# A change to a kernel

A Trainium2 kernel in Tile. Each change is traced through the code before it is run; then its result is given, and at the end why.

## The inputs

From the reference program:

~~~python
D_MODEL = 1024
BATCH = 1
SEQ = 128
DEPTH = 1
DEC_BATCH = 1
DEC_SEQ = 512
PAST_LEN = 256
GRID_W = 64
D_MIX = D_MODEL
D_A = D_MIX // 2
D_B = D_MIX - D_A
H_A = 4
H_B = 4
DV_A = D_A // H_A
DK_A = DV_A // 2
DV_B = D_B // H_B
DK_B = DV_B // 2
R_ALPHA = 16
TAU_GLA = 16.0
CONV_K = 3
CHUNK = 64
D_FF = 4 * D_MODEL
EPS = 1e-6
SPLIT_SIZES = (H_A * DK_A, H_A * DK_A, D_A, D_A, 2 * R_ALPHA,
               H_B * DK_B, H_B * DK_B, D_B, D_B, 4 * H_B)
D_IN = sum(SPLIT_SIZES)
kernel_name = "hybrid_gla_mlstm_diffusion_step"
_drawn_inputs = setup_inputs
def setup_inputs(seed: int = 0) -> dict:
    key = jax.random.key(seed)
    ks = jax.random.split(key, 24)
    f32 = jnp.float32
    def nrm(k, shape, scale):
        return jax.random.normal(k, shape, f32) * scale
    gate_offset = jnp.array([0.0, 3.0, 0.0, 3.0], f32)[None, :, None]
    return {
        "x_prompt": nrm(ks[0], (BATCH, SEQ, D_MODEL), 1.0),
        "x_sample": nrm(ks[1], (DEC_BATCH, DEC_SEQ, D_MODEL), 1.0),
        "c": nrm(ks[2], (DEC_BATCH, D_MODEL), 1.0),
        "state_gla": nrm(ks[3], (DEC_BATCH, DEPTH, 2, H_A, DK_A, DV_A), 0.5),
        "state_mlstm_C": nrm(ks[4], (DEC_BATCH, DEPTH, 2, H_B, DK_B, DV_B), 0.5),
        "state_mlstm_n": jnp.abs(nrm(ks[5], (DEC_BATCH, DEPTH, 2, H_B, DK_B), 0.5)),
        "state_mlstm_m": nrm(ks[6], (DEC_BATCH, DEPTH, 2, H_B), 0.5),
        "c_ctx": nrm(ks[7], (D_MODEL,), 1.0),
        "w_ada": nrm(ks[8], (DEPTH, D_MODEL, 6 * D_MODEL), 0.5 * D_MODEL ** -0.5),
        "b_ada": nrm(ks[9], (DEPTH, 6 * D_MODEL), 0.02),
        "norm1_w": 1.0 + nrm(ks[10], (DEPTH, D_MODEL), 0.02),
        "norm2_w": 1.0 + nrm(ks[11], (DEPTH, D_MODEL), 0.02),
        "w_in": nrm(ks[12], (DEPTH, D_MODEL, D_IN), D_MODEL ** -0.5),
        "w_alpha2": nrm(ks[13], (DEPTH, 2, R_ALPHA, H_A * DK_A), R_ALPHA ** -0.5),
        "b_alpha": nrm(ks[14], (DEPTH, 2, H_A * DK_A), 0.1),
        "b_mgate": gate_offset + nrm(ks[15], (DEPTH, 4, H_B), 0.1),
        "conv_w": nrm(ks[16], (DEPTH, CONV_K, CONV_K, 2 * H_B * DK_B), 1.0 / CONV_K),
        "gnorm_a_w": 1.0 + nrm(ks[17], (DEPTH, D_A), 0.02),
        "gnorm_b_w": 1.0 + nrm(ks[18], (DEPTH, D_B), 0.02),
        "w_out": nrm(ks[19], (DEPTH, D_MIX, D_MODEL), D_MIX ** -0.5),
        "w_ff1": nrm(ks[20], (DEPTH, D_MODEL, D_FF), D_MODEL ** -0.5),
        "w_ff2": nrm(ks[21], (DEPTH, D_FF, D_MODEL), D_FF ** -0.5),
        "final_norm_w": 1.0 + nrm(ks[22], (D_MODEL,), 0.02),
    }
def setup_inputs(seed=0):
    import zlib
    import numpy as np
    out = dict(_drawn_inputs(seed))
    spreads = {}
    factors = {'state_gla': 8.0,
     'state_mlstm_C': 8.0,
     'state_mlstm_n': 21.42,
     'state_mlstm_m': 8.0,
     'norm2_w': 6.131,
     'gnorm_a_w': 32.727,
     'gnorm_b_w': 40.258,
     'final_norm_w': 8.044}
    for name, (base, spread) in spreads.items():
        noise = np.random.default_rng([zlib.crc32(name.encode()), seed]).standard_normal(out[name].shape)
        drawn = base * np.exp(spread * noise) if base else spread * noise
        out[name] = __import__('jax').numpy.asarray(drawn.astype(out[name].dtype))
    for name, factor in factors.items():
        out[name] = (out[name] * factor).astype(out[name].dtype)
    return out
~~~

## The kernel

This version passes the check below. Parts that the changes do not touch are left out, as marked.

~~~python
from contextlib import ExitStack
import numpy as np
import concourse.bacc as bacc
import concourse.bass as bass
import concourse.tile as tile
from concourse import mybir
from concourse._compat import with_exitstack
from concourse.bass_utils import run_bass_kernel_spmd
F32 = mybir.dt.float32
F32R = mybir.dt.float32r
BF16 = mybir.dt.bfloat16
U8 = mybir.dt.uint8
AF = mybir.ActivationFunctionType
ALU = mybir.AluOpType
PSUM = bass.MemoryType.PSUM
P = 128
D = 1024
NT = 5
T = NT * P
KT = D // P
EPS = 1e-6
SPANS = ((0, 384), (384, 640))
HALF = 320
HE = HALF + 2
CONDS = ((0, 0, P), (1, P, T))
GW = 64
AHEAD = 2
ROWS = 8
NEG = -1.0e30
MAIN_SET = "natural_log_exp_and_others"
CB_COND, CB_N1, CB_N2, CB_BAL, CB_CONV, CB_GN, CB_BIG, CB_BFG, CB_M0, CB_BA, CB_FN, CB_SC, CB_W = 0, 256, 264, 272, 276, 312, 320, 321, 322, 323, 371, 379, 381
KB_ID, KB_LM, KB_W = 0, 128, 320
def const_blob():
    k = np.zeros((P, KB_W), np.float32)
    k[:, KB_ID:KB_ID + P] = np.eye(P)
    s32 = (np.arange(P) % 32)[:, None]
    t32 = np.arange(32)[None, :]
    for i, m in enumerate((1, 2, 4, 8, 16)):
        k[:, KB_LM + 32 * i:KB_LM + 32 * (i + 1)] = (s32 // (2 * m) == t32 // (2 * m)) & (s32 // m != t32 // m)
    k[:, KB_LM + 160:KB_LM + 192] = s32 == t32
    return k
@with_exitstack
def hybrid_step(ctx: ExitStack, tc: tile.TileContext, I, O):
# ... lines 44 to 46 left out
    tt = dve.tensor_tensor
    stt = dve.scalar_tensor_tensor
    mm = nc.tensor.matmul
    dramp = ctx.enter_context(tc.tile_pool(name="dramp", bufs=1, space=bass.MemoryType.DRAM))
    const = ctx.enter_context(tc.tile_pool(name="const", bufs=1))
    hp = ctx.enter_context(tc.tile_pool(name="hp", bufs=1))
    stp = ctx.enter_context(tc.tile_pool(name="stp", bufs=2))
    whp = ctx.enter_context(tc.tile_pool(name="whp", bufs=3))
    wlp = ctx.enter_context(tc.tile_pool(name="wlp", bufs=3))
    sm = ctx.enter_context(tc.tile_pool(name="sm", bufs=4))
    pm = ctx.enter_context(tc.tile_pool(name="pm", bufs=3, space=PSUM))
    pxx = ExitStack()
    pools = {"px": pxx.enter_context(tc.tile_pool(name="pxs", bufs=3, space=PSUM, reuse_waits="tile"))}
    def bank(name):
        return pm.tile([P, 512], F32, tag="mm", name=name)
    def xbank(name):
        return pools["px"].tile([P, 512], F32, tag="mx", name=name)
    order = mybir.DependencyInfo(mybir.DependencyClass.NoSync, mybir.DependencyReason.DATA)
    tables = {"set": None, "users": []}
    def behind(late, early):
        tc.add_manual_dep(late, early.name, order, reason="issue order")
    def act(out, in_, func, **kw):
        ins = nc.scalar.activation(out, in_, func, **kw)
        if func in (AF.Exp, AF.Ln, AF.Silu, AF.Sigmoid):
            behind(ins.ins, tables["set"])
            tables["users"].append(ins.ins)
        return ins
    def act_set(name):
        ins = nc.scalar.preload_act_table_set(name).ins
        for u in tables["users"]:
            behind(ins, u)
        tables["set"], tables["users"] = ins, []
    def load(out, src):
        tc.keep_in_program_order(nc.sync.dma_start(out=out, in_=src))
    act_set("silu_and_others")
    cb = const.tile([P, CB_W], F32, name="cb")
    kb = const.tile([P, KB_W], F32, name="kb")
    ident = kb[:, KB_ID:KB_ID + P]
    def split_l(dst, src, hi, eng=None):
        return (eng or dve).tensor_tensor(out=dst, in0=src, in1=hi.bitcast(F32), op=ALU.subtract)
    wpools = [(whp, wlp)]
# ... lines 88 to 94 left out
    def fetch():
        src, scale = todo.pop(0)
        st = stp.tile([P, 1024], F32, tag="st", name="st")
# ... lines 98 to 100 left out
        wh = hp_.tile([P, 1024], F32R, tag="wh", name="wh")
        wl = lp_.tile([P, 1024], F32R, tag="wl", name="wl")
# ... lines 103 to 113 left out
    def weights():
        with tc.high_priority():
            while todo and len(ready) <= AHEAD:
                fetch()
        return ready.pop(0)
    def three(out, ah, al, bh, bl, start, stop, skip=False):
        mm(out, lhsT=ah, rhs=bh, start=start, stop=False, skip_group_check=skip)
        mm(out, lhsT=ah, rhs=bl, start=False, stop=False, skip_group_check=skip)
        mm(out, lhsT=al, rhs=bh, start=False, stop=stop, skip_group_check=skip)
    def rstd(ss, n, width, name):
        v = sm.tile([P, width], F32, tag="rs_v%d" % width, name=name + "_v")
        ts(out=v, in0=ss, scalar1=1.0 / n, scalar2=EPS, op0=ALU.mult, op1=ALU.add)
        r = sm.tile([P, width], F32, tag="rs_r%d" % width, name=name + "_r")
        act(r, v, AF.Ln)
        act(r, r, AF.Exp, scale=-0.5)
        t = sm.tile([P, width], F32, tag="rs_t%d" % width, name=name + "_t")
        tt(out=t, in0=r, in1=r, op=ALU.mult)
        stt(out=t, in0=t, scalar=-0.5, in1=v, op0=ALU.mult, op1=ALU.mult)
        stt(out=r, in0=t, scalar=1.5, in1=r, op0=ALU.add, op1=ALU.mult)
        return r
    def sum_mm(ps, parts, lo, hi, start=True, stop=True):
        for i, a in enumerate(parts):
            mm(ps[:, 0:hi - lo], lhsT=ones, rhs=a[:, lo:hi], start=start and i == 0, stop=stop and i == len(parts) - 1)
    def rstd_all(ps, r, v, t, lo, hi):
        n = hi - lo
        s = slice(lo, hi)
        act(r[:, s], ps[:, 0:n], AF.Ln, scale=1.0 / D, bias=eps)
        ts(out=v[:, s], in0=ps[:, 0:n], scalar1=1.0 / D, scalar2=EPS, op0=ALU.mult, op1=ALU.add)
        act(r[:, s], r[:, s], AF.Exp, scale=-0.5)
        tt(out=t[:, s], in0=r[:, s], in1=r[:, s], op=ALU.mult)
        stt(out=t[:, s], in0=t[:, s], scalar=-0.5, in1=v[:, s], op0=ALU.mult, op1=ALU.mult)
        stt(out=r[:, s], in0=t[:, s], scalar=1.5, in1=r[:, s], op0=ALU.add, op1=ALU.mult)
    eps = const.tile([P, 1], F32, name="eps")
    nc.gpsimd.memset(eps, EPS)
    ones = const.tile([P, P], F32, name="ones")
    nc.gpsimd.memset(ones, 1.0)
    twos = const.tile([P, 32], F32, name="twos")
    nc.gpsimd.memset(twos, 2.0)
    wz = const.tile([P, 512], BF16, name="wz")
    nc.gpsimd.memset(wz, 0.0)
    hH = hp.tile([P, KT, T + 2], F32R, name="hH")
    hL = hp.tile([P, KT, T + 2], F32R, name="hL")
    AB = const.tile([P, 6, KT, 2], F32, name="AB")
    SH1, SC1, G1, SH2, SC2, G2 = range(6)
    sc = const.tile([P, KT, 32], F32, name="sc")
    su = ExitStack()
    sup = su.enter_context(tc.tile_pool(name="sup", bufs=1, reuse_waits="tile"))
    wx = sup.tile([P, KT, 48], F32, name="wx")
    xT = sup.tile([P, KT, T], F32, name="xT")
# ... lines 163 to 168 left out
    wal0 = sup.tile([96, 512], F32, name="wal0")
    wal = const.tile([96, 512], F32R, name="wal")
# ... lines 171 to 173 left out
    b1c = const.tile([P, 2, KT], F32, name="b1c")
# ... lines 175 to 177 left out
    for k in range(KT):
        jk = sup.tile([P, T], F32, tag="jk", bufs=4, name="jk")
# ... lines 180 to 183 left out
    r1 = sup.tile([P, T], F32, name="r1")
    v1 = sup.tile([P, T], F32, name="v1")
    sqt = sup.tile([P, T], F32, name="sqt")
    def modulate(src, k):
        tmp = sup.tile([P, T], F32, tag="mt", bufs=2, name="mt")
        for cnd, lo, hi in CONDS:
            a, b = AB[:, SC1, k, cnd:cnd + 1], AB[:, SH1, k, cnd:cnd + 1]
            stt(out=tmp[:, lo:hi], in0=src[:, lo:hi], scalar=a, in1=r1[:, lo:hi], op0=ALU.mult, op1=ALU.mult)
            act(hH[:, k, lo:hi], tmp[:, lo:hi], AF.Identity, bias=b)
            stt(out=hL[:, k, lo:hi], in0=tmp[:, lo:hi], scalar=b, in1=hH[:, k, lo:hi].bitcast(F32),
                op0=ALU.add, op1=ALU.subtract)
    def ada_mm(pa, rnd, sts, n=512):
        m = 1024 // n
        for i in range(4):
            mm(pa[32 * i:32 * i + 32, 0:n], lhsT=sc[:, 4 * rnd + i, :],
               rhs=sts[i // m][:, n * (i % m):n * (i % m) + n], start=(rnd == 0), stop=(rnd == 1))
# ... lines 200 to 202 left out
        pt = xbank("adat")
# ... lines 204 to 209 left out
            def bc(ap):
                return ap[:, k].unsqueeze(2).to_broadcast([P, n, 2])
# ... lines 212 to 219 left out
    def feat_banks(name):
        a, b, c_ = bank(name + "a"), bank(name + "b"), bank(name + "c")
        return ((a[:, 0:384], c_[:, 0:256]), (b[:, 0:384], c_[:, 256:512]))
    def feat_flags(k, f, hf):
        return k == 0 and (hf == 0 or f == 0), k == KT - 1 and (hf == 0 or f == 1)
    wxs = sup.tile([P, KT, 112], F32R, name="wxs")
    nc.gpsimd.memset(wxs.bitcast(F32), 0.0)
    b0 = feat_banks("b0")
    bx = [pools["px"].tile([P, 512], F32, tag="bx%d" % i, bufs=1, name="bx%d" % i) for i in range(2)]
    w0 = []
    def ada_first(k):
        sts = []
        for r in range(2):
            st = sup.tile([P, 1024], F32, tag="sta", bufs=8, name="sta")
# ... lines 234 to 239 left out
        if k % 2 == 0:
            q = k // 2
            st0 = sup.tile([P, 512], F32, tag="st0", bufs=2, name="st0")
            s = slice(512 * (q % 2), 512 * (q % 2) + 512)
            load(st0, I["win0"][0, q // 2, :, s])
            if q % 2 == 0:
                w0.append((whp.tile([P, 1024], F32R, tag="wh", name="wh0"),
                           wlp.tile([P, 1024], F32R, tag="wl", name="wl0")))
# ... lines 248 to 253 left out
    def ada_first_cols(k, pa):
        ada_cols(pa, ((SH1, k, 1), (SC1, k, 1)), sup.tile([P, 256], F32, tag="mr", bufs=2, name="mr"))
    def first_mm(k):
        wh0, wl0 = w0[k // 4]
        for i, (w, h) in enumerate(((wh0, hH), (wl0, hH), (wh0, hL))):
            for f in range(2):
                o = (k % 4) * 256 + f * P
                for hf, (lo, hi) in enumerate(SPANS):
                    first, last = feat_flags(k, f, hf)
                    mm(b0[f][hf], lhsT=w[:, o:o + P], rhs=h[:, k, lo:hi], start=first and i == 0, stop=last and i == 2)
    def keep_warm(n):
        for i in range(n):
            mm(bx[0], lhsT=wz[:, 0:P], rhs=wz, start=True, stop=True)
    def extra_mm(k):
        for hf, (lo, hi) in enumerate(SPANS):
            for hl in (0, 1) if k == 0 else (1, 0):
                m = 48 if hl else 112
                mm(bx[hf][0:m, 0:hi - lo], lhsT=wxs[:, k, 0:m], rhs=(hH, hL)[hl][:, k, lo:hi],
                   start=k == 0 and not hl, stop=k == KT - 1 and not hl)
# ... lines 273 to 278 left out
        for hf, (lo, hi) in enumerate(SPANS):
            rstd_all(sps[hf], r1, v1, sqt, lo, hi)
        pas = {}
        def ada_next(*ks):
            for k in ks:
                if k < KT:
                    pas[k] = ada_first(k)
# ... lines 286 to 304 left out
    def evac_qk(pair, p, both=False):
        for f in range(2):
            for hf, (lo, hi) in enumerate(SPANS):
                o, w = zqk[:, p, 1 - f, lo:hi], 0.125 if f == 0 else 1.0
                if both and hf == 1:
                    ts(out=o, in0=pair[f][hf], scalar1=w, scalar2=None, op0=ALU.mult)
                else:
                    act(o, pair[f][hf], AF.Copy, scale=w)
# ... lines 313 to 318 left out
    keep = keep_st.enter_context(tc.tile_pool(name="keep", bufs=1, side="right", reuse_waits="tile"))
    big = mix.enter_context(tc.tile_pool(name="big", bufs=1, reuse_waits="tile"))
    t2p = mix.enter_context(tc.tile_pool(name="t2p", bufs=8, reuse_waits="tile"))
    def t2(name, n=512, dt=F32):
        return t2p.tile([P, n], dt, tag="t2", name=name)
    zqk = keep.tile([P, 2, 2, T], F32, tag="P1", name="zqk")
    igT = big.tile([P, T], F32, tag="igT", name="igT")
    lfT = big.tile([P, T], F32, tag="lfT", name="lfT")
    for t_ in (igT, lfT):
        nc.gpsimd.memset(t_, 0.0)
    gr = big.tile([48, T], F32, tag="gr", name="gr")
    ras = big.tile([96, T], F32R, tag="E", bufs=3, name="ras")
    for hf, (lo, hi) in enumerate(SPANS):
        n = hi - lo
        act(gr[:, lo:hi], bx[hf][64:112, 0:n], AF.Copy)
        tt(out=gr[:, lo:hi], in0=bx[hf][0:48, 0:n], in1=gr[:, lo:hi], op=ALU.add)
# ... lines 335 to 340 left out
    pools["px"] = pxx.enter_context(tc.tile_pool(name="px", bufs=4, space=PSUM, reuse_waits="tile"))
    pools["ada"] = pxx.enter_context(tc.tile_pool(name="pada", bufs=1, space=PSUM, reuse_waits="tile"))
# ... lines 343 to 345 left out
    def ada_steps():
        for b in range(4):
            pa = pools["ada"].tile([P, 512], F32, tag="ada", name="ada2")
            for rnd in range(2):
                with tc.high_priority():
                    sts = []
                    for kk in range(2):
                        st = stp.tile([P, 1024], F32, tag="sta", name="sta2")
# ... lines 354 to 361 left out
    def h_part(k, lo, hi):
        return hH[:, k, lo:hi], hL[:, k, lo:hi]
# ... lines 364 to 395 left out
    def proj_tok(dst, mixin=False, halves=(0, 1)):
        for hf in halves:
            proj_half("pt",
                      lambda c, n, a: act(dst[:, c:c + n, 256 * hf:256 * hf + 256], a, AF.Copy), mixin)
    rm = big.tile([P, T], F32, tag="rm", name="rm")
    nc.gpsimd.memset(rm, 1.0)
    nc.gpsimd.memset(rm.rearrange("p (c t) -> p c t", t=P)[:, :, 0:1], 0.0)
    lmask = const.tile([P, 6, 32], U8, name="lmask")
    dve.tensor_copy(lmask, kb[:, KB_LM:KB_LM + 192].rearrange("p (i t) -> p i t", t=32))
    bg = keep.tile([P, 2, 2, T], F32, tag="P3", name="bg")
    SA = big.tile([P, NT, 4, P], F32, tag="P4", name="SA")
    va = keep.tile([P, NT, 512], F32, tag="P2", name="va")
    def etile(name, dt=F32):
        return big.tile([P, 2, T], dt, tag="E", bufs=3, name=name)
    def chunks(ap):
        return ap.rearrange("p (c t) -> p c t", t=P)
    ebl = const.tile([P, 4, NT], F32, name="ebl")
# ... lines 413 to 425 left out
        tt(out=bg[:, p], in0=bg[:, p], in1=ua, op=ALU.subtract)
# ... lines 427 to 438 left out
        tt(out=e1[:, 0, :], in0=e1[:, 0, :], in1=Q0, op=ALU.mult)
        x1 = etile("x1")[:, 0, :]
        x1v, kv, qv = (a.rearrange("p (n j) -> p n j", j=2) for a in (x1, K0, e1[:, 0, :]))
        tt(out=x1v, in0=kv[:, :, ::-1], in1=qv, op=ALU.mult)
# ... lines 443 to 457 left out
    def diag_scores(Kx, Qx, name):
        out = []
        for h2 in range(2):
            ps = xbank(name)
            r = slice(64 * h2, 64 * h2 + 64)
            for c in range(NT):
                for b in range(4):
                    s = slice(c * P + 32 * b, c * P + 32 * b + 32)
                    mm(ps[32 * b:32 * b + 32, c * 32:c * 32 + 32], lhsT=Kx[r, s], rhs=Qx[r, s],
                       start=True, stop=True)
            out.append(ps[:, 0:160].rearrange("p (c t) -> p c t", t=32))
        return out
    def merge(p, i, ps):
        for h2 in range(2):
            dve.copy_predicated(sds[p][:, h2], lmask[:, i:i + 1, :].to_broadcast([P, NT, 32]), ps[h2])
# ... lines 473 to 475 left out
        def halves(ap):
            return ap.rearrange("p (n h m) -> p n h m", h=2, m=m)
# ... lines 478 to 480 left out
        tt(out=ek[:, :, 0, :], in0=rf, in1=fv[:, :, 0, :], op=ALU.subtract)
        tt(out=ek[:, :, 1, :], in0=rb, in1=bv[:, :, 1, :], op=ALU.subtract)
        tt(out=eq[:, :, 0, :], in0=bv[:, :, 0, :], in1=rb, op=ALU.subtract)
        tt(out=eq[:, :, 1, :], in0=fv[:, :, 1, :], in1=rf, op=ALU.subtract)
        act(e, e, AF.Exp, scale=1.0 / 16.0)
        tt(out=e, in0=e, in1=zqk[:, p], op=ALU.mult)
# ... lines 487 to 538 left out
        tt(out=e, in0=e, in1=zqk[:, p, 0:1, :].to_broadcast([P, 2, T]), op=ALU.mult)
# ... lines 540 to 546 left out
    def stile(name):
        return big.tile([P, 4, 129], F32, tag="S", bufs=4, name=name)
    def step_chunks(j):
        return (0, 0) if j < 0 else (1 + j, 4 - j)
    S = [None] + [stile("S%d" % c) for c in range(1, NT)]
# ... lines 552 to 581 left out
    def head_norm(views, ss_name):
        ss = sm.tile([P, 4], F32, tag="hss", name=ss_name)
        jk = t2("hjk")
        for h in range(4):
            act(jk[:, h * P:(h + 1) * P], views[h], AF.Square, accum_out=ss[:, h:h + 1])
        return rstd(ss, P, 4, ss_name)
    def gla_out(c):
        po = [xbank("oa%d" % i) for i in range(2)]
        tk = slice(c * P, (c + 1) * P)
        for p in range(2):
            o = [t_[:, p * P:(p + 1) * P] for t_ in po]
            for h2 in range(2):
                h = 2 * p + h2
                mm(o[h2], lhsT=SA[:, c, h, :], rhs=va[:, c, h * P:(h + 1) * P], start=True, stop=(c == 0))
                if c > 0:
                    mm(o[h2], lhsT=bg[:, p, h2, tk], rhs=S[c][:, h, 0:P], start=False, stop=True)
        return [po[h % 2][:, (h // 2) * P:(h // 2 + 1) * P] for h in range(4)]
# ... lines 599 to 603 left out
    gdr = dramp.tile([2, 2, 4, T], F32, name="gdr")
    R = slice(0, 36)
    er = etile("er")
    lx = er[:, 0, :]
    FT = er[:, 1, :]
# ... lines 609 to 617 left out
    tt(out=lfT[R], in0=lfT[R], in1=lx[R], op=ALU.subtract)
# ... lines 619 to 621 left out
        def dirv(ap, lo, hi):
            return ap[r, lo:hi] if z == 0 else ap[r, lo:hi][:, ::-1]
# ... lines 624 to 632 left out
    mp = const.tile([P, NT], F32, name="mp")
# ... lines 634 to 642 left out
    tt(out=igT[R], in0=igT[R], in1=FT[R], op=ALU.subtract)
    tt(out=FT[R], in0=FT[R], in1=mT[R], op=ALU.subtract)
    tt(out=chunks(lfT[R]), in0=chunks(FT[R]), in1=mp[R].unsqueeze(2).to_broadcast([36, NT, P]), op=ALU.add)
# ... lines 646 to 650 left out
        tt(out=chunks(t4[64 + 32 * z:64 + 32 * z + 4]), in0=chunks(igT[r]),
           in1=chunks(FT[r])[:, :, col:col + 1].to_broadcast([4, NT, P]), op=ALU.add)
# ... lines 653 to 664 left out
    cin = big.tile([P, 4, T], F32, tag="P5", name="cin")
    cout = big.tile([P, 4, T], F32, tag="P4", name="cout")
    for fh in range(2):
        def evac_c(acc):
            for f in range(2):
                for hf, (lo, hi) in enumerate(SPANS):
                    act(cin[:, 2 * fh + f, lo:hi], acc[f][hf], AF.Copy)
        proj_feat("cf", evac_c, True)
    for f in range(4):
        def wtap(dy, dx):
            i = CB_CONV + 9 * f + 3 * (dy + 1) + dx + 1
            return cb[:, i:i + 1]
# ... lines 677 to 695 left out
    vb = keep.tile([P, NT, 4, 129], F32, tag="P6", name="vb")
    nc.gpsimd.memset(vb[:, :, :, P:P + 1], 1.0)
    for hf in range(2):
        def evac_v(c, n, a):
            for i in range(n):
                act(vb[:, c + i, 2 * hf:2 * hf + 2, 0:P], a[:, i, :].rearrange("p (h v) -> p h v", v=P), AF.Copy)
# ... lines 702 to 705 left out
    ew = const.tile([P, NT, 100], F32, name="ew")
# ... lines 707 to 710 left out
    acol = const.tile([P, NT, 36], F32, name="acol")
    act(acol, pta[:, 0:180].rearrange("p (c w) -> p c w", w=36), AF.Copy)
    qw = big.tile([P, 2, 2, 512], F32, tag="P5", name="qw")
    abl = const.tile([P, 2, 2, 4], F32, name="abl")
# ... lines 715 to 720 left out
    C = [stile("C0")]
# ... lines 722 to 758 left out
    zga = keep.tile([P, NT, 512], F32, tag="P1", name="zga")
    pxx.close()
    pxx = ExitStack()
    psc = pxx.enter_context(tc.tile_pool(name="psc", bufs=2, space=PSUM, reuse_waits="tile"))
    pno = pxx.enter_context(tc.tile_pool(name="pno", bufs=3, space=PSUM, reuse_waits="tile"))
    zob = keep.tile([P, NT, 512], F32, tag="P3", name="zob")
    def mls_scores(c):
# ... lines 766 to 780 left out
        pq = [psc.tile([P, 512], F32, tag="sc", name="pq") for h2 in range(2)]
# ... lines 782 to 790 left out
    def mls_out(c, sbs):
        nb = etile("nb").rearrange("p z t -> p (z t)")[:, 0:1032].rearrange("p (z h v) -> p z h v", z=2, v=129)
        rows = [slice(0, 64), slice(64, P)]
        for z in range(2):
            pn = [pno.tile([P, 512], F32, tag="pn", name="pn") for h2 in range(2)]
# ... lines 796 to 806 left out
        den = sm.tile([P, 2, 4], F32, tag="den", name="den")
        dv = nb[:, :, :, P]
        stt(out=den, in0=dv, scalar=-1.0, in1=dv, op0=ALU.mult, op1=ALU.max)
        tt(out=den, in0=den, in1=ew[:, c, 0:64].rearrange("p (z w) -> p z w", w=32)[:, :, 0:4], op=ALU.max)
        dve.reciprocal(den, den)
        tt(out=nb[:, :, :, 0:P], in0=nb[:, :, :, 0:P], in1=den.unsqueeze(3).to_broadcast([P, 2, 4, P]), op=ALU.mult)
        hs = t2("hs")
        tt(out=hs.rearrange("p (h v) -> p h v", v=P), in0=nb[:, 0, :, 0:P], in1=nb[:, 1, :, 0:P], op=ALU.add)
# ... lines 815 to 825 left out
    def ob_half(hf):
        s = slice(256 * hf, 256 * hf + 256)
        proj_half("ob", lambda c, n, a: act(zob[:, c:c + n, s], a, AF.Sigmoid if hf else AF.Copy))
    ob_half(0)
    pxx.close()
    pools["px"] = ctx.enter_context(tc.tile_pool(name="px2", bufs=5, space=PSUM, reuse_waits="tile"))
    mix.close()
    ffp = ctx.enter_context(tc.tile_pool(name="ffp", bufs=1, reuse_waits="tile"))
    xr = ffp.tile([P, KT, T], F32, tag="X", name="xr")
    for k in range(KT):
        nc.scalar.dma_start(out=xr[:, k, :], in_=I["xT"][k])
    opst = ctx.enter_context(ExitStack())
    opp = opst.enter_context(tc.tile_pool(name="opp", bufs=1, reuse_waits="tile"))
    va4 = va.rearrange("p c (h v) -> p c h v", v=P)
    zga4 = zga.rearrange("p c (h v) -> p c h v", v=P)
    zob4 = zob.rearrange("p c (h v) -> p c h v", v=P)
    outs = [tuple(opp.tile([P, 4, T], F32R, name="oa" + n) for n in "HL")]
    def gate_out(src, gate, out, c, h0, n):
        v = src[:, c, h0:h0 + n, 0:P]
        tt(out=v, in0=v, in1=gate[:, c, h0:h0 + n], op=ALU.mult)
        pt = xbank("oT")
        for i in range(n):
            nc.tensor.transpose(pt[:, i * P:(i + 1) * P], v[:, i, :], ident)
        t_ = pt[:, 0:P * n].rearrange("p (i t) -> p i t", t=P)
        oh_, ol_ = (o[:, h0:h0 + n, c * P:(c + 1) * P] for o in out)
        act(oh_, t_, AF.Copy)
        split_l(ol_, t_, oh_)
    def silu_rows(cr):
        nc.scalar.dma_start(out=cr[:, 0:2, :], in_=I["crep"].unsqueeze(0).to_broadcast([P, 2, D]))
        for n in range(2):
            act(cr[:, 2, :], cr[:, n, :], AF.Sigmoid)
            nc.gpsimd.tensor_tensor(out=cr[:, n, :], in0=cr[:, n, :], in1=cr[:, 2, :], op=ALU.mult)
        return cr
    def ada_dot(g, ft, after=None):
        st = stp.tile([P, 1024], F32, tag="sta", name="stg")
        nc.gpsimd.dma_start(out=st, in_=I["adag"][0 if g == SH2 else 1, ft])
        for n in range(2):
            a = AB[:, g, ft, n:n + 1]
            i = stt(out=junk if g == G2 else cr[:, 2, :], in0=st, scalar=1.0, in1=cr[:, n, :], op0=ALU.mult, op1=ALU.mult, accum_out=a)
            if after is not None:
                behind(i.ins, after)
            tt(out=a, in0=a, in1=cb[:, CB_BA + 8 * g + ft:CB_BA + 8 * g + ft + 1], op=ALU.add)
# ... lines 868 to 872 left out
    outs.append(tuple(keep.tile([P, 4, T], F32R, tag=t, name="ob" + t) for t in ("P2", "P1")))
    for hf in range(2):
# ... lines 875 to 881 left out
    cr = silu_rows(opp.tile([P, 3, 1024], F32, name="cr"))
    act_set(MAIN_SET)
    crd = dramp.tile([2, D], F32, name="crd")
    nc.gpsimd.dma_start(out=crd.unsqueeze(0), in_=cr[0:1, 0:2, :])
    def o_part(k, lo, hi):
        return tuple(t_[:, k % 4, lo:hi] for t_ in outs[k // 4])
    def pieces(lo, hi):
        return [(c, max(a, lo), min(b, hi)) for c, a, b in CONDS if max(a, lo) < min(b, hi)]
    sq2 = ffp.tile([P, T + 4], F32, name="sq2")
    def square_add(acc, src, k, lo, hi):
        if k == 0:
            act(acc[:, lo:hi], src[:, lo:hi], AF.Square)
        else:
            jk = ffp.tile([P, T], F32, tag="u", bufs=2, name="jk2")
            act(jk[:, lo:hi], src[:, lo:hi], AF.Square)
            tt(out=acc[:, lo:hi], in0=acc[:, lo:hi], in1=jk[:, lo:hi], op=ALU.add)
    hf = [keep.tile([P, 4, T + 2], F32, tag=t, name="hf" + t) for t in ("P3", "P6")]
# ... lines 899 to 901 left out
    for b in range(4):
        def evac_o(acc):
            for f in range(2):
                k = 2 * b + f
                for hf, (lo, hi) in enumerate(SPANS):
                    for c, p0, p1 in pieces(lo, hi):
                        stt(out=xr[:, k, p0:p1], in0=acc[f][hf][:, p0 - lo:p1 - lo], scalar=AB[:, G1, k, c:c + 1],
                            in1=xr[:, k, p0:p1], op0=ALU.mult, op1=ALU.add)
        proj_feat("wo", evac_o, part=o_part)
        for f in range(2):
# ... lines 912 to 914 left out
            for c, p0, p1 in CONDS:
                act(hk[:, p0:p1], xr[:, k, p0:p1], AF.Copy, scale=AB[:, SC2, k, c:c + 1])
            n = HALF if k < 4 else T
            act(hH[:, k, 0:n], hk[:, 0:n], AF.Copy)
            split_l(hL[:, k, 0:n], hk[:, 0:n], hH[:, k, 0:n])
    r2 = ffp.tile([P, T], F32, name="r2")
    v2 = ffp.tile([P, T + 4], F32, name="v2")
    for lo, hi in SPANS:
        ps = xbank("ssq")
        sum_mm(ps, (sq2,), lo, hi)
        rstd_all(ps, r2, v2, sq2, lo, hi)
    opst.close()
    tp = ctx.enter_context(tc.tile_pool(name="tp", bufs=1, reuse_waits="tile"))
    tH = tp.tile([P, 2, 3, 4, HE], F32R, tag="T", name="tHL")
    tH, tL = tH[:, 0], tH[:, 1]
    tq = ExitStack()
    tqp = tq.enter_context(tc.tile_pool(name="tqp", bufs=2, reuse_waits="tile"))
    lo, up = slice(0, HALF), slice(HALF, T + 2)
    act(hH[:, 4:8, T:T + 2], hf[1][:, :, T:T + 2], AF.Copy)
    split_l(hL[:, 4:8, T:T + 2], hf[1][:, :, T:T + 2], hH[:, 4:8, T:T + 2])
    def comb(name):
        return tqp.tile([P, 4, HE], F32, tag="t", name=name)
    def store(t_, h, l, n=HE):
        act(h, t_[:, :, 0:n], AF.Copy)
        split_l(l, t_[:, :, 0:n], h)
    t1 = comb("t1")
    tt(out=t1[:, :, lo], in0=hf[0][:, :, HALF:T], in1=hf[0][:, :, lo], op=ALU.subtract)
    dve.tensor_copy(t1[:, :, HALF:HE], hf[0][:, :, T:T + 2])
    store(t1, hH[:, 0:4, up], hL[:, 0:4, up])
    t2_ = comb("t2_")
    tt(out=t2_, in0=hf[1][:, :, up], in1=t1, op=ALU.subtract)
    store(t2_, tH[:, 0], tL[:, 0])
    t3 = comb("t3")
    tt(out=t3, in0=hf[1][:, :, up], in1=hf[0][:, :, up], op=ALU.subtract)
    store(t3, tH[:, 1], tL[:, 1])
    t4_ = comb("t4_")
    tt(out=t4_[:, :, lo], in0=hf[1][:, :, lo], in1=t2_[:, :, lo], op=ALU.subtract)
    store(t4_, tH[:, 2, :, lo], tL[:, 2, :, lo], HALF)
# ... lines 953 to 955 left out
    T1 = (hH[:, 0:4, up], hL[:, 0:4, up])
    T2, T3, T4 = ((tH[:, i], tL[:, i]) for i in range(3))
    T4 = tuple(t[:, :, lo] for t in T4)
    tq.close()
    keep_st.close()
    ff = ctx.enter_context(tc.tile_pool(name="ff", bufs=1, reuse_waits="tile"))
    assert not todo and not ready
    issued = []
    def in_order(ins):
        if issued:
            behind(ins.ins, issued[-1])
        issued.append(ins.ins)
    def direct(p):
        with tc.high_priority():
            wh = whp.tile([P, 1024], F32R, tag="wh", name="wh")
            wl = wlp.tile([P, 1024], F32R, tag="wl", name="wl")
            in_order(nc.gpsimd.dma_start(out=wh, in_=I["wff1"][p]))
            act(wl, wh.bitcast(F32), AF.Copy, scale=-1.0)
            in_order(nc.gpsimd.dma_start(out=wl, in_=I["wff1"][p], accum_op=ALU.add))
        w = [(wh[:, 512 * i:512 * i + 512], wl[:, 512 * i:512 * i + 512]) for i in range(2)]
        return {"A11": w[0], "A12": w[1]}
    def combined(p):
        with tc.high_priority():
            s1 = stp.tile([P, 1024], F32, tag="st", name="s1")
            load(s1, I["wff1"][p])
            s2 = stp.tile([P, 1024], F32, tag="st", name="s2")
            load(s2, I["wff1"][p + 16])
            a, b = slice(0, 512), slice(512, 1024)
            s3 = stp.tile([P, 1024], F32, tag="sta", name="s3")[:, 0:512]
            tt(out=s3, in0=s1[:, a], in1=s2[:, a], op=ALU.subtract)
            tt(out=s2[:, a], in0=s2[:, a], in1=s2[:, b], op=ALU.add)
            tt(out=s1[:, a], in0=s2[:, a], in1=s1[:, a], op=ALU.subtract)
            tt(out=s1[:, b], in0=s1[:, b], in1=s1[:, a], op=ALU.subtract)
            out = {}
            for name, src in (("S2", s1[:, a]), ("S1", s2[:, a]), ("S3", s3), ("A22", s2[:, b]), ("S4", s1[:, b])):
                h = ff.tile([P, 512], F32R, tag=name + "h", name=name + "h")
                l = ff.tile([P, 512], F32R, tag=name + "l", name=name + "l")
                act(h, src, AF.Copy)
                split_l(l, src, h)
                out[name] = (h, l)
        return out
    def second(p):
        out = []
        with tc.high_priority():
            for f in (p, p + 16):
                st = stp.tile([P, 1024], F32, tag="st", name="st2")
                load(st, I["wff2"][f])
                wh = whp.tile([P, 1024], F32R, tag="wh", name="wh")
                wl = wlp.tile([P, 1024], F32R, tag="wl", name="wl")
                act(wh, st, AF.Copy)
                split_l(wl, st, wh)
                out.append((wh, wl))
        return out
    def prod(ps, A, B, start):
        n = B[0].shape[2]
        for k in range(4):
            s = slice(k * P, (k + 1) * P)
            three(ps[:, 0:n], A[0][:, s], A[1][:, s], B[0][:, k, :], B[1][:, k, :], start and k == 0, k == 3, skip=True)
    us = [sq2[:, 0:HE], sq2[:, HE:2 * HE], ff.tile([P, HE], F32, name="u3")]
    for t_ in us:
        dve.memset(t_[:, HALF:HE], 0.0)
    m2, m3 = v2[:, 0:HE], v2[:, HE:2 * HE]
    splits = []
    def head(p, w):
        a = xbank("pa") if p < 3 else bank("pa")
        u = us[p % 3]
        prod(a, w["A11"], B11, True)
        act(u[:, lo], a[:, lo], AF.Copy)
        return a, u
    def finish(z, p, f, m):
        for c, p0, p1 in CONDS:
            act(z[:, p0:p1], z[:, p0:p1], AF.Relu, bias=m[:, HALF + c:HALF + c + 1])
        act(z, z, AF.Square)
        g = ff.tile([P, 2, T], F32R, tag="g", bufs=4, name="g")
        act(g[:, 0], z, AF.Copy)
        splits.append(split_l(g[:, 1], z, g[:, 0]).ins)
        return g[:, 0], g[:, 1]
    def ff1(p, w, early=None):
        a, u = early or head(p, w)
        z0 = ffp.tile([P, T], F32, tag="u", bufs=2, name="z0")
        z1 = ffp.tile([P, T], F32, tag="u", bufs=2, name="z1")
        b = (xbank if p < 3 else bank)("pb")
        c = (xbank if p < 1 else bank)("pc")
        if early:
            tt(out=z0[:, lo], in0=a[:, lo], in1=r2[:, lo], op=ALU.mult)
        first = [(b, "S2", T2), (c, "S1", T1)]
        for ps, s, t_ in (first[::-1] if p == 0 else first):
            prod(ps, w[s], t_, True)
        tt(out=m2, in0=b[:, 0:HE], in1=u, op=ALU.add)
        prod(b, w["S3"], T3, False)
        tt(out=m3, in0=b[:, 0:HE], in1=u, op=ALU.add)
        tt(out=m3, in0=c[:, 0:HE], in1=m3, op=ALU.add)
        if not early:
            prod(a, w["A12"], B21, False)
            tt(out=z0[:, lo], in0=a[:, lo], in1=r2[:, lo], op=ALU.mult)
        prod(c, w["S4"], B22, False)
        tt(out=m2, in0=c[:, 0:HE], in1=m2, op=ALU.add)
        tt(out=z0[:, HALF:T], in0=m2[:, lo], in1=r2[:, HALF:T], op=ALU.mult)
        g0 = finish(z0, p, p, m2)
        prod(b, w["A22"], T4, False)
        tt(out=z1[:, HALF:T], in0=m3[:, lo], in1=r2[:, HALF:T], op=ALU.mult)
        tt(out=z1[:, lo], in0=b[:, lo], in1=u[:, lo], op=ALU.add)
        tt(out=z1[:, lo], in0=z1[:, lo], in1=r2[:, lo], op=ALU.mult)
        g1 = finish(z1, p, p + 16, m3)
        return g0, g1
    cr = ff.tile([P, 2560], F32, tag="rows", name="cr")
    junk = cr[:, 2048:2560].bitcast(BF16)
    cr = cr[:, 0:2048].rearrange("p (n k) -> p n k", k=D)
    nc.scalar.dma_start(out=cr, in_=crd.unsqueeze(0).to_broadcast([P, 2, D]))
    xtd = dramp.tile([NT, P, D], F32, name="xtd")
    def to_tokens(c):
        for q in range(2):
            pt = xbank("xT")
            for i in range(4):
                nc.tensor.transpose(pt[:, i * P:(i + 1) * P], xr[:, 4 * q + i, c * P:(c + 1) * P], ident)
            t_ = ffp.tile([P, T], F32, tag="u", bufs=2, name="xq")[:, 0:512]
            act(t_, pt, AF.Copy)
            nc.sync.dma_start(out=xtd[c, :, 512 * q:512 * q + 512], in_=t_)
    def g2_rows():
        rows = ff.tile([P, 2, 1024], F32, tag="rows", name="g2r")
        for n in range(2):
            for q in range(2):
                pt = xbank("g2")
                gb = ffp.tile([P, T], F32, tag="u", bufs=2, name="gb")
                for i in range(4):
                    s = slice(i * P, (i + 1) * P)
                    ts(out=gb[:, s], in0=ones, scalar1=AB[:, G2, 4 * q + i, n:n + 1], scalar2=None, op0=ALU.mult)
                    nc.tensor.transpose(pt[:, s], gb[:, s], ident)
                act(rows[:, n, 512 * q:512 * q + 512], pt, AF.Copy)
        return rows
    def cond(c):
        return 0 if c == 0 else 1
    def ff2(g, gs, w, evac):
        for c in range(NT):
            for n in range(2):
                s = slice(512 * n, 512 * n + 512)
                ps = xbank("ff2")
                for k in range(2):
                    three(ps, gs[k][0][:, c * P:(c + 1) * P], gs[k][1][:, c * P:(c + 1) * P],
                          w[k][0][:, s], w[k][1][:, s], k == 0, k == 1)
                evac(c, n, s, ps)
    def acc_y(g):
        def ev(c, n, s, ps):
            if g == 0:
                act(y[:, c, s], ps, AF.Copy)
            else:
                tt(out=y[:, c, s], in0=ps, in1=y[:, c, s], op=ALU.add)
            if g == 14:
                tt(out=y[:, c, s], in0=y[:, c, s], in1=rows[:, cond(c), s], op=ALU.mult)
                tt(out=xt[:, c, s], in0=y[:, c, s], in1=xt[:, c, s], op=ALU.add)
        return ev
    sums = {}
    def last(c, n, s, ps):
        t_ = ffp.tile([P, T], F32, tag="u", bufs=2, name="yg")[:, 0:512]
        tt(out=t_, in0=ps, in1=rows[:, cond(c), s], op=ALU.mult)
        tt(out=xt[:, c, s], in0=t_, in1=xt[:, c, s], op=ALU.add)
        if n == 0:
            sums[c] = sm.tile([P, 3], F32, tag="ss3", name="ss3")
        ss = sums[c]
        act(t_, xt[:, c, s], AF.Square, accum_out=ss[:, n:n + 1])
        if n == 0:
            return
        tt(out=ss[:, 2:3], in0=ss[:, 0:1], in1=ss[:, 1:2], op=ALU.add)
        r = rstd(ss[:, 2:3], D, 1, "r3")
        for i in range(2):
            h = slice(512 * i, 512 * i + 512)
            stt(out=xt[:, c, h], in0=xt[:, c, h], scalar=r[:, 0:1], in1=late[:, NT, h], op0=ALU.mult, op1=ALU.mult)
            (nc.scalar if i else nc.sync).dma_start(out=O["out_y"][c, :, h], in_=xt[:, c, h])
    heads = {}
    for p in range(3):
        w = direct(p)
        a, u = head(p, w)
        prod(a, w["A12"], B21, False)
        heads[p] = (a, u)
    w1 = combined(0)
    g = {0: ff1(0, w1, heads[0])}
    for c in range(NT):
        to_tokens(c)
    y = ffp.tile([P, NT, D], F32, tag="X", name="y")
    for p in range(1, 17):
        if p < 16:
            w1 = combined(p)
            if p >= 3:
                w1.update(direct(p))
            g[p] = ff1(p, w1, heads.get(p))
            if 4 <= p < 12:
                ada_dot(G2, p - 4, splits[-1])
            if p == 13:
                rows = g2_rows()
            if p == 15:
                late = tp.tile([P, NT + 1, D], F32, tag="T", name="late")
                xt = late[:, 0:NT, :]
                nc.scalar.dma_start(out=late[:, NT, :], in_=I["fnw"].to_broadcast([P, D]))
                for c in range(NT):
                    nc.sync.dma_start(out=xt[:, c, :], in_=xtd[c])
        w2 = second(p - 1)
        ff2(p - 1, g.pop(p - 1), w2, acc_y(p - 1) if p < 16 else last)
def lay_out(x_prompt, x_sample, c, state_gla, state_mlstm_C, state_mlstm_n, state_mlstm_m, c_ctx, w_ada, b_ada,
# ... lines 1154 to 1156 left out
    def col(v):
        return np.asarray(v, f).reshape(-1, P).T
    a = {}
    xs = np.concatenate([np.asarray(x_prompt, f).reshape(-1, D), np.asarray(x_sample, f).reshape(-1, D)])
    a["xT"] = np.ascontiguousarray(xs.T).reshape(KT, P, T)
    a["fnw"] = np.asarray(final_norm_w, f).reshape(1, D)
    cb = np.zeros((P, CB_W), f)
    cond = np.zeros((P, KT, 32), f)
# ... lines 1165 to 1205 left out
    a["walpha"] = np.tile(wal.reshape(32, 512), (3, 1))
# ... lines 1207 to 1212 left out
    a["wout"] = np.ascontiguousarray(wo.transpose(3, 0, 2, 1, 4)).reshape(4, 2, P, 1024)
    w1 = np.asarray(w_ff1, f).reshape(KT, P, 32, P)
    a["wff1"] = np.ascontiguousarray(w1.transpose(2, 1, 0, 3)).reshape(32, P, 1024)
    a["wff2"] = np.asarray(w_ff2, f).reshape(32, P, 1024)
    return a
OUTS = {"out_y": (NT, P, D), "out_2": (P, 512), "out_3": (P, 4, 129), "out_5": (2, 4)}
def kernel(**inputs):
    arrays = lay_out(**inputs)
    nc = bacc.Bacc("TRN2", target_bir_lowering=False, num_devices=1)
    I = {n: nc.dram_tensor("in_%s_dram" % n, v.shape, mybir.dt.from_np(v.dtype), kind="ExternalInput").ap()
         for n, v in arrays.items()}
    O = {n: nc.dram_tensor("%s_dram" % n, s, F32, kind="ExternalOutput").ap() for n, s in OUTS.items()}
    with tile.TileContext(nc, schedule_with_timeline_sim=True) as tc:
        hybrid_step(tc, I, O)
    r = run_bass_kernel_spmd(nc, [{"in_%s_dram" % n: v for n, v in arrays.items()}], core_ids=[0])
    o = {n: np.asarray(r.results[0]["%s_dram" % n]) for n in OUTS}
    yt = o["out_y"].reshape(T, D)
    gla = o["out_2"].reshape(2, 64, 4, P).transpose(0, 2, 1, 3).reshape(1, 1, 2, 4, 64, P)
    cn = o["out_3"].reshape(P, 2, 2, 129).transpose(1, 2, 0, 3)
# ... lines 1232 to 1236 left out
~~~

## The check

Each version is built for the chip and then run in the instruction-level simulator with its race detector on. The run must end, and the outputs must be finite and agree with the reference within bounds. A version can fail by a data race, a semaphore race, a deadlock, NaN or inf, wrong values, a read of memory that it has not written, or a refusal by the build. The simulator fills memory that was never written with NaN and refuses most reads of bytes that still belong to an earlier tile. Tile gives a tile its slot at its first write; tiles of one tag take their slots in the order in which the code first writes them, while other ready work may be reordered; a deadlock over slots is found when the kernel is built.

## Change 1, to the kernel above

~~~diff
--- before.py
+++ after.py
@@ -927,13 +927,46 @@
     tp = ctx.enter_context(tc.tile_pool(name="tp", bufs=1, reuse_waits="tile"))
     tH = tp.tile([P, 2, 3, 4, HE], F32R, tag="T", name="tHL")
     tH, tL = tH[:, 0], tH[:, 1]
-    tq = ExitStack()
-    tqp = tq.enter_context(tc.tile_pool(name="tqp", bufs=2, reuse_waits="tile"))
     lo, up = slice(0, HALF), slice(HALF, T + 2)
+    sp = ctx.enter_context(tc.tile_pool(name="sp", bufs=1, reuse_waits="tile"))
+    def unit(pool, name, src):
+        h = pool.tile([P, 512], F32R, tag=name + "h", name=name + "h")
+        l = pool.tile([P, 512], F32R, tag=name + "l", name=name + "l")
+        act(h, src, AF.Copy)
+        split_l(l, src, h)
+        return h, l
+    def combined(p, out):
+        with tc.high_priority():
+            s1 = stp.tile([P, 1024], F32, tag="st", name="s1")
+            load(s1, I["wff1"][p])
+            s2 = stp.tile([P, 1024], F32, tag="st", name="s2")
+            load(s2, I["wff1"][p + 16])
+            a, b = slice(0, 512), slice(512, 1024)
+            if p == 0:
+                wh = whp.tile([P, 1024], F32R, tag="wh", name="wh")
+                wl = wlp.tile([P, 1024], F32R, tag="wl", name="wl")
+                act(wh, s1, AF.Copy)
+                split_l(wl, s1, wh)
+                out["A11"], out["A12"] = (wh[:, a], wl[:, a]), (wh[:, b], wl[:, b])
+            s3 = stp.tile([P, 1024], F32, tag="sta", name="s3")[:, 0:512]
+            tt(out=s3, in0=s1[:, a], in1=s2[:, a], op=ALU.subtract)
+            tt(out=s2[:, a], in0=s2[:, a], in1=s2[:, b], op=ALU.add)
+            tt(out=s1[:, a], in0=s2[:, a], in1=s1[:, a], op=ALU.subtract)
+            tt(out=s1[:, b], in0=s1[:, b], in1=s1[:, a], op=ALU.subtract)
+            order_ = [("S2", s1[:, a]), ("S1", s2[:, a]), ("S3", s3)]
+            for name, src in order_:
+                out[name] = unit(sp, name, src)
+        return s2[:, b], s1[:, b]
+    def last_unit(out, src):
+        with tc.high_priority():
+            out["A22"] = unit(ff, "A22", src[0])
+            out["S4"] = unit(ff, "S4", src[1])
+    w0 = {}
+    s4 = combined(0, w0)
     act(hH[:, 4:8, T:T + 2], hf[1][:, :, T:T + 2], AF.Copy)
     split_l(hL[:, 4:8, T:T + 2], hf[1][:, :, T:T + 2], hH[:, 4:8, T:T + 2])
     def comb(name):
-        return tqp.tile([P, 4, HE], F32, tag="t", name=name)
+        return keep.tile([P, 4, HE], F32, tag="P%d" % (1 + int(name[1]) % 2), name=name)
     def store(t_, h, l, n=HE):
         act(h, t_[:, :, 0:n], AF.Copy)
         split_l(l, t_[:, :, 0:n], h)
@@ -956,7 +989,6 @@
     T1 = (hH[:, 0:4, up], hL[:, 0:4, up])
     T2, T3, T4 = ((tH[:, i], tL[:, i]) for i in range(3))
     T4 = tuple(t[:, :, lo] for t in T4)
-    tq.close()
     keep_st.close()
     ff = ctx.enter_context(tc.tile_pool(name="ff", bufs=1, reuse_waits="tile"))
     assert not todo and not ready
@@ -974,26 +1006,6 @@
             in_order(nc.gpsimd.dma_start(out=wl, in_=I["wff1"][p], accum_op=ALU.add))
         w = [(wh[:, 512 * i:512 * i + 512], wl[:, 512 * i:512 * i + 512]) for i in range(2)]
         return {"A11": w[0], "A12": w[1]}
-    def combined(p):
-        with tc.high_priority():
-            s1 = stp.tile([P, 1024], F32, tag="st", name="s1")
-            load(s1, I["wff1"][p])
-            s2 = stp.tile([P, 1024], F32, tag="st", name="s2")
-            load(s2, I["wff1"][p + 16])
-            a, b = slice(0, 512), slice(512, 1024)
-            s3 = stp.tile([P, 1024], F32, tag="sta", name="s3")[:, 0:512]
-            tt(out=s3, in0=s1[:, a], in1=s2[:, a], op=ALU.subtract)
-            tt(out=s2[:, a], in0=s2[:, a], in1=s2[:, b], op=ALU.add)
-            tt(out=s1[:, a], in0=s2[:, a], in1=s1[:, a], op=ALU.subtract)
-            tt(out=s1[:, b], in0=s1[:, b], in1=s1[:, a], op=ALU.subtract)
-            out = {}
-            for name, src in (("S2", s1[:, a]), ("S1", s2[:, a]), ("S3", s3), ("A22", s2[:, b]), ("S4", s1[:, b])):
-                h = ff.tile([P, 512], F32R, tag=name + "h", name=name + "h")
-                l = ff.tile([P, 512], F32R, tag=name + "l", name=name + "l")
-                act(h, src, AF.Copy)
-                split_l(l, src, h)
-                out[name] = (h, l)
-        return out
     def second(p):
         out = []
         with tc.high_priority():
@@ -1064,19 +1076,19 @@
     nc.scalar.dma_start(out=cr, in_=crd.unsqueeze(0).to_broadcast([P, 2, D]))
     xtd = dramp.tile([NT, P, D], F32, name="xtd")
     def to_tokens(c):
+        t_ = ff.tile([P, 2, T], F32, tag="g", bufs=4, name="xq").rearrange("p i t -> p (i t)")
         for q in range(2):
             pt = xbank("xT")
             for i in range(4):
                 nc.tensor.transpose(pt[:, i * P:(i + 1) * P], xr[:, 4 * q + i, c * P:(c + 1) * P], ident)
-            t_ = ffp.tile([P, T], F32, tag="u", bufs=2, name="xq")[:, 0:512]
-            act(t_, pt, AF.Copy)
-            nc.sync.dma_start(out=xtd[c, :, 512 * q:512 * q + 512], in_=t_)
+            act(t_[:, 512 * q:512 * q + 512], pt, AF.Copy)
+        nc.sync.dma_start(out=xtd[c], in_=t_[:, 0:D])
     def g2_rows():
         rows = ff.tile([P, 2, 1024], F32, tag="rows", name="g2r")
         for n in range(2):
             for q in range(2):
                 pt = xbank("g2")
-                gb = ffp.tile([P, T], F32, tag="u", bufs=2, name="gb")
+                gb = stp.tile([P, 1024], F32, tag="sta", name="gb")
                 for i in range(4):
                     s = slice(i * P, (i + 1) * P)
                     ts(out=gb[:, s], in0=ones, scalar1=AB[:, G2, 4 * q + i, n:n + 1], scalar2=None, op0=ALU.mult)
@@ -1102,39 +1114,41 @@
                 tt(out=y[:, c, s], in0=ps, in1=y[:, c, s], op=ALU.add)
             if g == 14:
                 tt(out=y[:, c, s], in0=y[:, c, s], in1=rows[:, cond(c), s], op=ALU.mult)
-                tt(out=xt[:, c, s], in0=y[:, c, s], in1=xt[:, c, s], op=ALU.add)
+                if n == 1:
+                    nc.gpsimd.dma_start(out=y[:, c, :], in_=xtd[c], accum_op=ALU.add)
         return ev
     sums = {}
     def last(c, n, s, ps):
         t_ = ffp.tile([P, T], F32, tag="u", bufs=2, name="yg")[:, 0:512]
         tt(out=t_, in0=ps, in1=rows[:, cond(c), s], op=ALU.mult)
-        tt(out=xt[:, c, s], in0=t_, in1=xt[:, c, s], op=ALU.add)
+        tt(out=y[:, c, s], in0=t_, in1=y[:, c, s], op=ALU.add)
         if n == 0:
             sums[c] = sm.tile([P, 3], F32, tag="ss3", name="ss3")
         ss = sums[c]
-        act(t_, xt[:, c, s], AF.Square, accum_out=ss[:, n:n + 1])
+        act(t_, y[:, c, s], AF.Square, accum_out=ss[:, n:n + 1])
         if n == 0:
             return
         tt(out=ss[:, 2:3], in0=ss[:, 0:1], in1=ss[:, 1:2], op=ALU.add)
         r = rstd(ss[:, 2:3], D, 1, "r3")
         for i in range(2):
             h = slice(512 * i, 512 * i + 512)
-            stt(out=xt[:, c, h], in0=xt[:, c, h], scalar=r[:, 0:1], in1=late[:, NT, h], op0=ALU.mult, op1=ALU.mult)
-            (nc.scalar if i else nc.sync).dma_start(out=O["out_y"][c, :, h], in_=xt[:, c, h])
+            stt(out=y[:, c, h], in0=y[:, c, h], scalar=r[:, 0:1], in1=late[:, h], op0=ALU.mult, op1=ALU.mult)
+            (nc.scalar if i else nc.sync).dma_start(out=O["out_y"][c, :, h], in_=y[:, c, h])
     heads = {}
     for p in range(3):
-        w = direct(p)
+        w = direct(p) if p else w0
         a, u = head(p, w)
         prod(a, w["A12"], B21, False)
         heads[p] = (a, u)
-    w1 = combined(0)
-    g = {0: ff1(0, w1, heads[0])}
+    last_unit(w0, s4)
     for c in range(NT):
         to_tokens(c)
+    g = {0: ff1(0, w0, heads[0])}
     y = ffp.tile([P, NT, D], F32, tag="X", name="y")
     for p in range(1, 17):
         if p < 16:
-            w1 = combined(p)
+            w1 = {}
+            last_unit(w1, combined(p, w1))
             if p >= 3:
                 w1.update(direct(p))
             g[p] = ff1(p, w1, heads.get(p))
@@ -1143,11 +1157,8 @@
             if p == 13:
                 rows = g2_rows()
             if p == 15:
-                late = tp.tile([P, NT + 1, D], F32, tag="T", name="late")
-                xt = late[:, 0:NT, :]
-                nc.scalar.dma_start(out=late[:, NT, :], in_=I["fnw"].to_broadcast([P, D]))
-                for c in range(NT):
-                    nc.sync.dma_start(out=xt[:, c, :], in_=xtd[c])
+                late = tp.tile([P, D], F32, tag="T", name="late")
+                nc.scalar.dma_start(out=late, in_=I["fnw"].to_broadcast([P, D]))
         w2 = second(p - 1)
         ff2(p - 1, g.pop(p - 1), w2, acc_y(p - 1) if p < 16 else last)
 def lay_out(x_prompt, x_sample, c, state_gla, state_mlstm_C, state_mlstm_n, state_mlstm_m, c_ctx, w_ada, b_ada,
~~~

### Trace

1. The diff, hunk by hunk.
- Pool `tqp` (tag "t", bufs=2) goes. Pool `sp` (bufs=1) comes, with tags S2/S1/S3, h and l.
- `combined` moves ahead of the combination block, takes `out`, and at p=0 also splits A11/A12 into `whp`/`wlp`. `last_unit` writes A22/S4 into `ff`.
- `comb` now takes `keep` tags `"P%d" % (1 + int(name[1]) % 2)`.
- `tq.close()` and the old `combined` are removed.
- `to_tokens` stages a whole row in an `ff` tile of tag "g" and issues one DMA. `gb` moves to `stp` tag "sta".
- `acc_y` at g=14 adds `xtd` into `y` by an accumulating DMA. `last` works on `y`. `late` shrinks to [P, D].
- The main flow runs `last_unit(w0, s4)`, then `to_tokens`, then `ff1(0)`.

2. Names. `w0` was the list that `first_mm` reads as `w0[k // 4]`. Rebinding it to a dict matters only if `first_mm` or `ada_first`, which appends to it, is called afterwards. Both belong to the first projection, long before `tp`, and `b0` is the target of `first_mm`. `ff` is used in `last_unit` before its definition in the text, but the first call is `last_unit(w0, s4)`, after `ff = ctx.enter_context(...)`. Closed by that line.

3. `combined(0, w0)`. s1 and s2 are loaded by `load` from `I["wff1"][0]` and `[16]`, both [P, 1024]. `act(wh, s1, AF.Copy)` and `split_l(wl, s1, wh)` come before the subtractions overwrite s1, so A11 and A12 hold the original halves. S2, S1 and S3 are written from s1[:, a], s2[:, a] and s3. The return value keeps s2[:, b] and s1[:, b], which are A22's and S4's sources; `last_unit` maps src[0] to A22 and src[1] to S4, as the old list did. The tags "st" (bufs=2) stay held until `last_unit(w0, s4)`. Does anything in between need "st"? `direct(1)` and `direct(2)` use only `whp`/`wlp`, which have three slots for three tiles. No wait cycle arises there.

4. Space. `tqp` held 2 * 4 * 322 * 4 = 10304 bytes per partition; `sp` holds 6 * 2048 = 12288. While `keep` is open this adds 1984 bytes. Later `ff` loses the same 12288. The total cannot be formed from the printed lines, and the growth is small.

5. `comb`, run by hand. The argument of `int` is `name[1]`:
- "t1": 1 % 2 = 1, tag P2.
- "t2_": 2 % 2 = 0, tag P1.
- "t3": 3 % 2 = 1, tag P2.
- "t4_": 4 % 2 = 0, tag P1.
`keep` has bufs=1, so P1 and P2 have one slot each. A tile of [P, 4, 322] takes 5152 bytes; P1 held `zqk` of 10240 bytes, so the size fits.

6. First tenants. The slots P2 and P1 hold the `outs[1]` pair, read by `o_part` in the "wo" projection. That projection is earlier and its reads do not depend on the combination block. t1 can therefore take P2 once they end, and t2_ can take P1.

7. t2_: `tt(out=t2_, in0=hf[1][:, :, up], in1=t1, ...)` reads t1 in P2 and writes P1. Distinct slots. `store(t1, ...)` and this instruction are t1's last printed readers. t3 is `hf[1][:, :, up]` minus `hf[0][:, :, up]`, written into P2; it does not read t1, so t1 can be released first. This step closes: t3's first write only waits for earlier work.

8. t4_: `tt(out=t4_[:, :, lo], in0=hf[1][:, :, lo], in1=t2_[:, :, lo], op=ALU.subtract)`. This is the first write of t4_, so it is the instruction that must obtain the slot of P1. The only slot of P1 holds t2_. Can t2_ be released before it? The instruction itself reads t2_, as `in1`. A release depends on all accessors of its tile, so the release of t2_ waits for this subtraction, and the subtraction waits for the release of t2_. It is a cycle of one instruction, independent of the order in which other ready work is picked.

9. Did the old arrangement have the same shape? There one tag "t" with bufs=2 served all four. t1 took one slot, t2_ the other, t3 the slot of t1. When t4_ came, t3 had been read for the last time by `store(t3, ...)`, so its slot became free while t2_ stayed in place. t4_ could take the slot of t3. The new tags take that choice away: t4_ may use P1 only, and the slot of t3 is P2. The omitted lines after `store(t4_, ...)` follow the instruction and can only add readers, not remove this one.

10. `reuse_waits="tile"` on `keep`: could it let the write overlay its own operand? The printed code gives no case where the first write of a bufs=1 tile reads the previous tenant of the slot. t2_ is a separate tile with a live read at that point, so nothing printed frees it.

11. Remaining places. `to_tokens`: "g" is [P, 2, T], 1280 floats flat; columns 0 to 1023 are written by q=0 and q=1 and read as `t_[:, 0:D]`. With c from 0 to 4 and four slots, c=4 waits for the DMA of c=0, which nothing later blocks. Banks: heads 0 to 2 hold three of five `px2` slots, "xT" rotates over two, then `ff1(0)` takes b and c in those two. Fits.

12. `gb` writes 512 of 1024 columns and the transposes read only those. The accumulating DMA is issued from `nc.gpsimd`; the Trainium skill ties accumulation to that path. The multiplies for n=0 and n=1 of `y[:, c]` precede it, and `last` reads y after it through tracked dependencies. `late[:, h]` matches its new 2-D shape. `y` enters tag X after `to_tokens` has read `xr`. These close.

13. Weighing. The one fault is at t4_: its first write needs the single P1 slot that t2_ occupies while the same instruction reads t2_. It holds on every schedule, and slot deadlocks are met while the kernel is built, before any value is computed. The forecast is a deadlock found at the build.

Verdict before the run: it deadlocks (chance of passing: 4 in 100).

### Result

The version deadlocked.

~~~text
DeadlockException: Deadlock detected!
Tile late_8377 (needed by I-8378, InstDMACopy from kernel.py::1161) is waiting for a slot of tag 'T' of pool 'tp' (bufs=1); all of that tag's slots are held by tHL_4572.
Tile t4__4616 (needed by I-4617, InstTensorTensor from kernel.py::984) is waiting for a slot of tag 'P1' of pool 'keep' (bufs=1); all of that tag's slots are held by t2__4608.
Tile xT_4748 (needed by I-4749, InstMatmult from kernel.py::1083) is waiting for a slot of tag 'mx' of pool 'px2' (bufs=5); all of that tag's slots are held by pa_4662, pa_4693, xT_4728, xT_4734, xT_4742.
If the tiles on a line above must be live at the same time, raise bufs= for their tag or give some of them another tag.
  line 1236, in kernel: with tile.TileContext(nc, schedule_with_timeline_sim=True) as tc:
~~~

## Trying a fix

Step 8 found it: t4__4616 waits at I-4617 for the only P1 slot, held by t2__4608, which that instruction reads. The late_8377 and xT_4748 lines are likely downstream. The repair needs another slot for t4_: P2, free after store(t3, ...).

~~~diff
--- before.py
+++ after.py
@@ -967,5 +967,5 @@
     split_l(hL[:, 4:8, T:T + 2], hf[1][:, :, T:T + 2], hH[:, 4:8, T:T + 2])
     def comb(name):
-        return keep.tile([P, 4, HE], F32, tag="P%d" % (1 + int(name[1]) % 2), name=name)
+        return keep.tile([P, 4, HE], F32, tag="P1" if name == "t2_" else "P2", name=name)
     def store(t_, h, l, n=HE):
         act(h, t_[:, :, 0:n], AF.Copy)
~~~

P2 serves t1, t3 and t4_ in turn, and each predecessor's printed readers end before the next first write; t2_ stays in P1. Tile sizes are unchanged. Left-out lines after store(t4_, ...) likely do not read t3, since the old two slots also needed one freed. The remaining risk is a fault hidden so far: the held head and xT banks, space, or the accumulating DMA into y. These look sound in the printed lines. Chance of passing: 84 in 100.

The patched version passed the check.

The pass confirms that moving t4_ to P2 ends the cycle. It also bears out that the `late_8377` and `xT_4748` waits needed no edit. The try leaned on left-out lines for t3: the pass shows that none of them keeps t3's slot from t4_, but not that none of them reads t3, since a read that does not wait for t4_ can run before t4_'s first write. The hunks were tested only together, and the patched version was not run on a chip. The patch cures the fault and keeps the change; t4_'s first write waits for t3's last use, as it did before. The printed code shows no other place to mend.

## Why change 1 failed

The rule that decides the case is Tile's: a tile gets its slot at its first write, and the tile there before it is released after all its accessors. An instruction that makes such a first write therefore cannot read the holder of its tag's only slot. Before the change, tag "t" with bufs=2 protected these lines: t2_ kept one slot, and t4_ took the other, which t1 and then t3 had used.

On a chip. The build stops while the instructions are being ordered, so no program exists and nothing reaches a chip.

The trace in hindsight. The forecast was right, and step 8 decided it. The arithmetic of step 5 (1, 0, 1, 0) and of step 4 (10304 and 12288 bytes, difference 1984) recounts correctly. Step 10 left open whether `reuse_waits="tile"` might permit the overlay; the result settles that it did not here. Step 4 formed no total, and step 6 leaned on left-out lines; the pass of the patched version shows that neither stopped the build. Step 11 found the bank count sufficient, and the xT line in the message does not refute it, since the patched version keeps those lines. Its split of the five slots, three for the heads and two for xT, is however not the one at the stop, where the message lists two pa tiles and three xT tiles.

To carry over. When tiles are moved to tags with fewer slots, check for each tile's first write whether some use of the tile that must give up its slot is that same instruction, or has to wait for it.
